# A change to a kernel

A Trainium2 kernel in Tile. Each change is traced through the code before it is run; then its result is given, and at the end why.

## The inputs

From the reference program:

~~~python
D_MODEL = 1024
BATCH = 1
SEQ = 512
DEPTH = 1
DEC_BATCH = 8
DEC_SEQ = 4
PAST_LEN = 4096
PAGE_SIZE = 128
SSD_INNER = D_MODEL
SSD_HEAD_DIM = 64
SSD_HEADS = SSD_INNER // SSD_HEAD_DIM
SSD_GROUPS = 2
SSD_STATE = 64
SSD_CONV = 4
SSD_CONV_CH = SSD_INNER + 2 * SSD_GROUPS * SSD_STATE
MLSTM_INNER = D_MODEL
MLSTM_HEADS = 4
MLSTM_HEAD_DIM = MLSTM_INNER // MLSTM_HEADS
CHUNK = 128
D_FF = ((8 * D_MODEL // 3 + 255) // 256) * 256
FFN_CONV = 3
IN_SPLITS = (SSD_INNER, SSD_CONV_CH, SSD_HEADS, MLSTM_INNER, MLSTM_INNER, MLSTM_INNER,
             2 * MLSTM_HEADS, MLSTM_INNER, 2 * D_MODEL)
N_IN = SSD_INNER + SSD_CONV_CH + SSD_HEADS + 4 * MLSTM_INNER + 2 * MLSTM_HEADS + 2 * D_MODEL
ALPHA = (2 * DEPTH) ** 0.25
BETA = (8 * DEPTH) ** -0.25
EPS = 1e-5
kernel_name = "hybrid_ssd_mlstm_convffn_step"
_first_inputs = setup_inputs
_narrow_inputs = setup_inputs
~~~

The reference program's inputs, by name, type and shape:

~~~text
x_prompt: float32 [1, 512, 1024]
x_sample: float32 [8, 4, 1024]
state_ssd: float32 [1, 8, 16, 64, 64]
state_ssd_conv: float32 [1, 8, 3, 1280]
state_mlstm_c: float32 [1, 8, 4, 256, 256]
state_mlstm_n: float32 [1, 8, 4, 256]
state_mlstm_m: float32 [1, 8, 4]
state_ffn_conv: float32 [1, 8, 2, 5632]
w_in: float32 [1, 1024, 8472]
ssd_conv_w: float32 [1, 4, 1280]
ssd_conv_b: float32 [1, 1280]
ssd_dt_bias: float32 [1, 16]
ssd_a_log: float32 [1, 16]
ssd_d: float32 [1, 16]
ssd_norm_w: float32 [1, 1024]
mlstm_gate_b: float32 [1, 8]
mlstm_norm_w: float32 [1, 1024]
w_branch_a: float32 [1, 1024, 1024]
w_branch_b: float32 [1, 1024, 1024]
w_out: float32 [1, 1024, 1024]
ln1_g: float32 [1, 1024]
ln1_b: float32 [1, 1024]
ffn_w_up: float32 [1, 1024, 5632]
ffn_conv_w: float32 [1, 3, 5632]
ffn_conv_b: float32 [1, 5632]
ffn_w_down: float32 [1, 2816, 1024]
ln2_g: float32 [1, 1024]
ln2_b: float32 [1, 1024]
~~~

## The kernel

This version passes the check below. Parts that the changes do not touch are left out, as marked.

~~~python
from contextlib import ExitStack
import concourse.bass as bass
import concourse.tile as tile
from concourse import mybir
from concourse._compat import with_exitstack
F32 = mybir.dt.float32
F32R = mybir.dt.float32r
BF16 = mybir.dt.bfloat16
AF = mybir.ActivationFunctionType
ALU = mybir.AluOpType
PSUM = bass.MemoryType.PSUM
T = 544
TP = 512
HF = ((0, 272), (272, 544))
NB = 8
DFF = 2816
NF = DFF // 128
ALPHA = 2.0 ** 0.25
EPS = 1e-5
BIG = 2.0 ** 100
_P = {}
_n = 0
for _name, _w in (
    ("rb", 1), ("cw", 40), ("cb", 10), ("dd", 8), ("nw", 8), ("mw", 8),
    ("g1", 8), ("b1", 8), ("g2", 8), ("b2", 8), ("fw", 132), ("fb", 44),
    ("arow", 1), ("m0", 8),
):
    _P[_name] = (_n, _n + _w)
    _n += _w
NPRM = _n
_C = {}
_n = 0
for _name, _w in (
    ("ident", 128), ("tri", 128), ("tri32", 32), ("mean", 128), ("ones", 128), ("bm", 8),
    ("bmq", 256), ("sgn", 1), ("sela", 16), ("selm", 4), ("selg", 128), ("m8", 8), ("g2", 2),
    ("rg", 64),
):
    _C[_name] = (_n, _n + _w)
    _n += _w
NCON = _n
@with_exitstack
def hybrid_step(ctx: ExitStack, tc: tile.TileContext, h):
    nc = tc.nc
    V, S, G, PE = nc.vector, nc.scalar, nc.gpsimd, nc.tensor
    con = ctx.enter_context(tc.tile_pool(name="con", bufs=1))
    wp = ctx.enter_context(tc.tile_pool(name="wp", bufs=2))
    kt = ctx.enter_context(tc.tile_pool(name="kt", bufs=1))
    pmm = ctx.enter_context(tc.tile_pool(name="pmm", bufs=4, space=PSUM))
    pms = ctx.enter_context(tc.tile_pool(name="pms", bufs=4, space=PSUM))
    def xt(name, dt=F32R):
        return kt.tile([128, T], dt, tag="x", name=name, bufs=16)
    def yt(shape, name, dt=F32):
        return kt.tile(shape, dt, tag="y", name=name, bufs=32)
    def qt(shape, name, dt=F32):
        return kt.tile(shape, dt, tag="q", name=name, bufs=12)
    def mm_ps(name="mm"):
        return pmm.tile([128, 512], F32, tag="mm", name=name)
    def ps(name="ps"):
        return pms.tile([128, 512], F32, tag="ps", name=name)
    def split(hi, lo, src, scale=None):
        if scale is None:
            S.copy(hi, src)
            V.tensor_sub(lo, src, hi.bitcast(F32))
        else:
            S.activation(hi, src, AF.Copy, scale=scale)
            V.scalar_tensor_tensor(lo, src, scale, hi.bitcast(F32), ALU.mult, ALU.subtract)
    def w_tiles():
        raw = wp.tile([128, 1024], F32, tag="raw", name="wraw", bufs=3)
        wh = wp.tile([128, 1024], F32R, tag="wh", name="wh", bufs=2)
        wl = wp.tile([128, 1024], F32R, tag="wl", name="wl", bufs=2)
        return raw, wh, wl
    def load_w(src, n=1024):
        with tc.high_priority(offset=1000000):
            return load_w_(src, n)
    def load_w_(src, n):
        raw, wh, wl = w_tiles()
        nc.sync.dma_start(out=raw[:, :n], in_=src)
        split(wh[:, :n], wl[:, :n], raw[:, :n])
        return wh, wl
    def gemm_k(psl, w0, w1, x, first, last, halves=(0, 1)):
        xh, xl = x
        for p, hf in zip(psl, halves):
            a, b = HF[hf]
            PE.matmul(p[:, :272], w0, xh[:, a:b], start=first, stop=False)
            PE.matmul(p[:, :272], w0, xl[:, a:b], start=False, stop=False)
        for p, hf in zip(psl, halves):
            a, b = HF[hf]
            PE.matmul(p[:, :272], w1, xh[:, a:b], start=False, stop=last)
    def gemm(srcs, X, halves=(0, 1)):
        if not isinstance(srcs, list):
            srcs = [(srcs, 8)]
        psl = [mm_ps() for _ in halves]
        kk = 0
        for src, nk in srcs:
            wh, wl = load_w(src, nk * 128)
            for k in range(nk):
                c = slice(k * 128, k * 128 + 128)
                gemm_k(psl, wh[:, c], wl[:, c], X[kk], kk == 0, kk == len(X) - 1, halves)
                kk += 1
        return psl
    epsc = con.tile([128, 3], F32, name="epsc")
    V.memset(epsc[:, 0:1], EPS)
    V.memset(epsc[:, 1:2], -0.5)
    V.memset(epsc[:, 2:3], 4 * EPS)
    warm = yt([128, 128], "warm", BF16)
    V.memset(warm, 1.0)
    S.copy(warm[:, 0:1], epsc[:, 0:1])
    pwarm = ps("pwarm")
    for i in range(36):
        PE.matmul(pwarm[:, 0:128], warm, warm, start=True, stop=True)
    X = []
    psf = [[mm_ps(), mm_ps()] for _ in range(2)] + [[ps(), ps()] for _ in range(2)]
    prm = con.tile([128, NPRM], F32, name="prm")
    cst = con.tile([128, NCON], F32, name="cst")
    for k2 in range(4):
        raw, wh, wl = w_tiles()
        for k in (2 * k2, 2 * k2 + 1):
            c = slice((k % 2) * 512, (k % 2) * 512 + 512)
            xr = yt([128, T], "xraw")
            nc.sync.dma_start(out=xr, in_=h["xT"][k])
            nc.scalar.dma_start(out=raw[:, c], in_=h["w0"][k])
            X.append((xt("xh"), xt("xl")))
            split(X[k][0], X[k][1], xr)
            split(wh[:, c], wl[:, c], raw[:, c])
            for i in range(4):
                d = slice((k % 2) * 512 + i * 128, (k % 2) * 512 + i * 128 + 128)
                gemm_k(psf[i], wh[:, d], wl[:, d], X[k], k == 0, k == 7)
    nc.scalar.dma_start(out=prm, in_=h["prm"])
    nc.scalar.dma_start(out=cst, in_=h["cst"])
    def P(name, i=None, n=1):
        a, b = _P[name]
        return prm[:, a:b] if i is None else prm[:, a + i : a + i + n]
    def C(name):
        a, b = _C[name]
        return cst[:, a:b]
    ident = C("ident")
    sela = con.tile([64, 16], F32R, name="sela")
    V.tensor_copy(sela, C("sela")[0:64])
    selw = con.tile([64, 4], F32R, name="selw")
    V.tensor_copy(selw, C("selm")[0:64])
    selm = con.tile([64, 4], F32R, name="selm")
    V.tensor_scalar(selm, C("selm")[0:64], -1.0, None, ALU.mult)
    identb = con.tile([128, 128], BF16, name="identb")
    V.tensor_copy(identb, ident)
    mneg = con.tile([128, 4, 128], BF16, name="mneg")
    V.tensor_scalar(
        mneg, C("tri").unsqueeze(1).to_broadcast([128, 4, 128]), BIG, -BIG, ALU.mult, ALU.add
    )
    mneg32 = con.tile([128, 16, 32], BF16, name="mneg32")
    V.memset(mneg32, 0.0)
    V.tensor_scalar(
        mneg32[0:32], C("tri32")[0:32].unsqueeze(1).to_broadcast([32, 16, 32]), BIG, -BIG,
        ALU.mult, ALU.add,
    )
    w1 = h["w1"]
    OFF = dict(z=0, xs=8, q=15, k=23, v=31, o=39, ga=47, gb=55)
    mixp = ExitStack()
    big = mixp.enter_context(tc.tile_pool(name="big", bufs=1))
    work = mixp.enter_context(tc.tile_pool(name="work", bufs=1))
    def w2(shape, name, dt=F32):
        return work.tile(shape, dt, tag="w2", name=name, bufs=5)
    def w4(shape, name, dt=F32):
        return work.tile(shape, dt, tag="w4", name=name, bufs=3)
    def tiny(shape, name, dt=F32):
        return work.tile(shape, dt, tag="tiny", name=name, bufs=6)
    tm = big.tile([128, 5, 128], F32, name="tm")
    mHL = big.tile([64, T], F32R, name="mHL")
    wHL = big.tile([64, T], F32R, name="wHL")
    wcb = big.tile([128, 4, 12], F32, name="wcb")
    wse = big.tile([32, 4], F32, name="wse")
    dend = big.tile([32, 16], F32, name="dend")
    mo = big.tile([36, 9], F32, name="mo")
    smp = big.tile([128, 24, 32], F32, name="smp")
    def hl(dst, src, a):
        n = a.stop - a.start
        G.memset(dst.bitcast(F32), 0.0)
        S.copy(dst[0:n], src[a])
        (V if a.start else G).tensor_sub(dst[32 : 32 + n], src[a], dst[0:n].bitcast(F32))
    R = slice(32, 36)
    def row(n, name):
        return qt([n, T], name)
    rmask = row(36, "rmask")
    nc.scalar.dma_start(out=rmask, in_=h["rmask"])
    u = row(68, "u")
    for p, (a, b) in zip(psf[0], HF):
        V.tensor_scalar(
            u[:, a:b], p[0:68, :272], P("rb")[0:68], C("sgn")[0:68], ALU.add, ALU.mult
        )
    ea, w_, lw, z0 = (row(36, n) for n in ("ea", "w_", "lw", "z0"))
# ... lines 190 to 192 left out
    S.activation(ea, ea, AF.Exp, scale=-1.0)
    V.tensor_scalar(w_, ea, 1.0, None, ALU.add)
    S.activation(lw, w_, AF.Ln)
    V.scalar_tensor_tensor(w_, w_, -1.0, ea, ALU.add, ALU.subtract)
    V.tensor_scalar(ea, ea, -0.5, 1.0, ALU.mult, ALU.add)
    V.tensor_mul(w_, w_, ea)
    V.scalar_tensor_tensor(w_, u[0:36], 0.0, w_, ALU.max, ALU.subtract)
# ... lines 200 to 208 left out
    acs = row(16, "acs")
    V.tensor_tensor_scan(acs, rmask[0:16], dtar[0:16], 0.0, ALU.mult, ALU.add)
    ecs = row(16, "ecs")
    S.activation(ecs, acs, AF.Exp)
    V.tensor_scalar(rt[64:80], acs, -1.0, None, ALU.mult)
    aHL = qt([64, T], "aHL", F32R)
    hl(aHL, acs, slice(0, 16))
    eHL = qt([64, T], "eHL", F32R)
    hl(eHL, ecs, slice(0, 16))
    lf, bcu, gr = ea, w_, u
    V.tensor_scalar(lf[R], sp[R], -1.0, None, ALU.mult)
    V.tensor_tensor_scan(bcu[R], rmask[R], lf[R], 0.0, ALU.mult, ALU.add)
    V.tensor_copy(gr[R], u[64:68])
    V.tensor_sub(gr[R], gr[R], bcu[R])
# ... lines 223 to 227 left out
    mrow, mt, mp, wi = lw, ea, w_, z0
    V.tensor_tensor_scan(mrow[R], z0[R], gr[R], 0.0, ALU.add, ALU.max)
    hl(mHL, mrow, R)
    V.tensor_add(mt[R], bcu[R], mrow[R])
    V.tensor_scalar(mp[R, 0:128], mrow[R, 0:128], -1.0, None, ALU.mult)
    V.tensor_sub(
        mp[R, 128:512].rearrange("p (c t) -> p c t", c=3),
# ... lines 235 to 246 left out
    V.tensor_copy(mo[R, 1:9], mt[R, 515:544:4])
    nc.gpsimd.dma_start(out=h["o_m"], in_=mo[R])
    wb = tiny([36, 4, 12], "wb")
    id4 = ident[R, R].unsqueeze(2)
# ... lines 251 to 256 left out
    pw = ps("pw")
    PE.matmul(pw[:, 0:48], C("ones")[R], wb[R].rearrange("p h e -> p (h e)"), start=True, stop=True)
    V.tensor_copy(wcb, pw[:, 0:48].rearrange("p (h e) -> p h e", h=4))
    ws = tiny([128, 32], "ws")
# ... lines 261 to 287 left out
    xs = [yt([128, T], "xs") for _ in range(8)]
    def conv(j, psl):
        raw = yt([128, 571], "craw")
        G.memset(raw[:, 0:3], 0.0)
        rs_ = raw[:, 515:571].rearrange("p (b i) -> p b i", b=8)
        G.tensor_copy(rs_[:, :, 0:3], hist[:, j])
        with tc.high_priority(offset=1000000):
            S.copy(raw[:, 3:275], psl[0][:, :272])
            S.copy(raw[:, 275:515], psl[1][:, :240])
            S.copy(rs_[:, :, 3:7], psl[1][:, 240:272].rearrange("p (b i) -> p b i", b=8))
        G.tensor_copy(cvo[:, j, 0:3], raw[:, 512:515])
        G.tensor_copy(cvo[:, j, 3:27].rearrange("p (b i) -> p b i", b=8), rs_[:, :, 4:7])
# ... lines 300 to 303 left out
        for t in range(1, 3):
            V.scalar_tensor_tensor(
                acc[:, 0:568], raw[:, t : t + 568], P("cw", 4 * j + t), acc[:, 0:568],
                ALU.mult, ALU.add,
            )
        dst = bt if j == 8 else ct if j == 9 else xs[j]
        V.scalar_tensor_tensor(
            dst[:, 0:512], raw[:, 3:515], P("cw", 4 * j + 3), acc[:, 0:512], ALU.mult, ALU.add
# ... lines 312 to 325 left out
    SM = slice(512, 544)
# ... lines 327 to 393 left out
        py = ps("py")
# ... lines 395 to 440 left out
        V.tensor_copy(on, C("ones")[0:64])
# ... lines 442 to 448 left out
        PE.matmul(p3, identb, mneg32, start=False, stop=True)
# ... lines 450 to 534 left out
        py = ps("py")
# ... lines 536 to 546 left out
    def qkv_head(hd):
        out = []
        for s in range(3):
            for d in range(2):
                j = 2 * hd + d
                psl = gemm(w1[OFF["qkv"[s]] + j], X)
                t_ = qt([128, T], "qkv"[s])
                for p, (a, b) in zip(psl, HF):
                    S.copy(t_[:, a:b], p[:, :272])
                G.tensor_copy(smp[:, 8 * s + j], t_[:, SM])
                out.append(t_)
        return out[0:2], out[2:4], out[4:6]
    heads = [qkv_head(hd) for hd in range(2)]
    sq = yt([128, T], "sqsum")
    Y = []
    for j in range(8):
        psl = gemm(w1[OFF["z"] + j], X)
# ... lines 564 to 575 left out
        split(yh, yl, xs[j], scale=P("nw", j))
        Y.append((yh, yl))
    rsa = big.tile([128, T], F32, name="rsa")
# ... lines 579 to 582 left out
    S.activation(rsa, rsa, AF.Exp, scale=-0.5)
# ... lines 584 to 598 left out
    def mlstm_head(hd, q, k, v):
        pwm = ps("pwm")
        p3 = pwm.rearrange("p (c t) -> p c t", c=4)
        PE.matmul(p3, identb, mneg, start=True, stop=False)
# ... lines 603 to 609 left out
        for c in range(4):
            tk = slice(c * 128, c * 128 + 128)
            for d in range(2):
                PE.matmul(pss[:, tk], k[d][:, tk], q[d][:, tk], start=d == 0, stop=d == 1)
# ... lines 614 to 620 left out
        for z in range(2):
            pv, pk = ps("pv"), ps("pk")
            for t_, p in ((v, pv), (k, pk)):
                for c in range(2):
                    for d in range(2):
                        o = c * 256 + d * 128
                        s = (2 * z + c) * 128
                        PE.transpose(p[:, o : o + 128], t_[d][:, s : s + 128], ident)
            S.copy(v1[:, 2 * z : 2 * z + 2, 0:256], pv.rearrange("p (c e) -> p c e", c=2))
            for c in range(2):
                V.tensor_scalar(
# ... lines 632 to 635 left out
        PE.matmul(
            pw, selw[0:36, hd : hd + 1].to_broadcast([36, 128]), wHL[0:36, 0:512], start=True, stop=True
        )
        for d in range(2):
            V.tensor_mul(q[d][:, 128:512], q[d][:, 128:512], pw[:, 128:512])
        num = w4([128, 4, 257], "num")
        ss = tiny([128, 4], "ss")
        cm = None
        for c in range(4):
            tk = slice(c * 128, c * 128 + 128)
            pn = ps("pn")
            PE.matmul(pn[:, 0:257], sw[:, c], v1[:, c, 0:257], start=True, stop=c == 0)
            if c:
                for d in range(2):
                    PE.matmul(pn[:, 0:257], q[d][:, tk], cm[:, d], start=False, stop=d == 1)
            S.activation(num[:, c, 0:256], pn[:, 0:256], AF.Square, accum_out=ss[:, c : c + 1])
            S.copy(num[:, c], pn[:, 0:257])
            cn = w2([128, 2, 257], "cmat")
            for d in range(2):
                pc = ps("pc")
                PE.matmul(
                    pc[:, 0:257], kw[:, c, d * 128 : d * 128 + 128], v1[:, c, 0:257], start=True, stop=True
                )
                if c:
                    V.scalar_tensor_tensor(
                        cn[:, d], cm[:, d], wcb[:, hd, c : c + 1], pc[:, 0:257], ALU.mult, ALU.add
                    )
                else:
                    V.tensor_copy(cn[:, d], pc[:, 0:257])
            cm = cn
        nc.gpsimd.dma_start(out=h["o_cp"][:, hd], in_=cm)
        rr = normalise(num, 128, tm[:, 0:4, 96 + hd], ss, 4)
        for c in range(4):
            V.tensor_scalar(num[:, c, 0:256], num[:, c, 0:256], rr[:, c : c + 1], None, ALU.mult)
        for d in range(2):
            ph = ps("ph")
            for c in range(4):
                PE.transpose(
                    ph[:, c * 128 : c * 128 + 128], num[:, c, d * 128 : d * 128 + 128], ident
                )
            S.copy(hmt[2 * hd + d][:, 0:512], ph)
    def mlstm_samples():
        tmc = tm[0:32, 4]
        pwm = ps("pwm")
        p3 = pwm[:, 0:128].rearrange("p (h t) -> p h t", h=4)
        PE.matmul(p3, identb, mneg32[:, 0:4], start=True, stop=False)
        for hd in range(4):
            PE.matmul(
                p3[:, hd], selm[0:36, hd : hd + 1].to_broadcast([36, 128]), mHL[0:36, SM],
                start=False, stop=hd == 3,
            )
        wt = tiny([32, 4, 32], "wts")
# ... lines 688 to 704 left out
        for z in range(2):
            pv, pk = ps("pv"), ps("pk")
            for j in range(4):
                PE.transpose(pv[0:32, j * 128 : j * 128 + 128], smp[:, 16 + 4 * z + j], ident)
                PE.transpose(pk[0:32, j * 128 : j * 128 + 128], smp[:, 8 + 4 * z + j], ident)
            S.copy(v1[:, 2 * z : 2 * z + 2, 0:256], pv[0:32].rearrange("p (h e) -> p h e", h=2))
            kw = w2([32, 2, 256], "kws")
            for i in range(2):
# ... lines 713 to 716 left out
            o = kst[:, 2 * z : 2 * z + 2]
            S.copy(o[0:32], kw)
            S.copy(o[64:96], kw)
            V.tensor_sub(o[32:64], kw, o[0:32].bitcast(F32))
            V.tensor_sub(o[96:128], kw, o[0:32].bitcast(F32))
        vst = w4([128, 4, 258], "vst", F32R)
        S.copy(vst[0:32], v1)
        S.copy(vst[32:64], v1)
        V.tensor_sub(vst[64:96], v1, vst[0:32].bitcast(F32))
        V.tensor_sub(vst[96:128], v1, vst[0:32].bitcast(F32))
        pw = ps("pw")
        for hd in range(4):
            PE.matmul(
                pw[:, hd * 32 : hd * 32 + 32], selw[0:36, hd : hd + 1].to_broadcast([36, 128]),
                wHL[0:36, SM], start=True, stop=True,
            )
        qs = w2([128, 4, 2, 32], "qs")
# ... lines 734 to 737 left out
        qp = [w2([128, 4, 2, 32], "qp", F32R) for _ in range(2)]
        split(qp[0], qp[1], qs)
        nums = [w2([32, 2, 257], "nums") for _ in range(2)]
        ss = tiny([128, 4], "ss")
        bmq = C("bmq").rearrange("p (b t) -> p b t", b=8)
        for hd in range(4):
            qm = []
            for d in range(2):
                t_ = qt([128, 576], "qm", F32R)
                G.memset(t_[:, 512:576].bitcast(F32), 0.0)
                o = t_[:, 0:512].rearrange("p (b a t) -> p b a t", b=8, a=2)
                for part in range(2):
# ... lines 750 to 752 left out
                    )
                qm.append(t_)
            pi = ps("pi")
            for b in range(8):
                c0 = qt([128, 2, 258], "c0")
                nc.sync.dma_start(out=c0, in_=h["c0"][hd, b])
                ch, cl = qt([128, 2, 258], "c0h", F32R), qt([128, 2, 258], "c0l", F32R)
                split(ch, cl, c0)
                for d in range(2):
                    for m_ in (ch, cl):
                        PE.matmul(
                            pi[:, 0:258], qm[d][:, 64 * b : 64 * b + 128], m_[:, d],
                            start=b == 0 and d == 0 and m_ is ch, stop=b == 7 and d == 1 and m_ is cl,
                        )
                if b == 0:
                    PE.matmul(pi[0:32, 0:257], sw[:, hd], v1[:, hd, 0:257], start=False, stop=False)
                vm = qt([128, 258], "vm", F32R)
                S.activation(vm, vst[:, hd].bitcast(F32), AF.Copy, scale=C("bm")[:, b : b + 1])
                for d in range(2):
                    pc = ps("pc")
                    PE.matmul(
                        pc[:, 0:258], kst[:, hd, d * 128 : d * 128 + 128], vm, start=True, stop=True
                    )
                    V.scalar_tensor_tensor(
                        c0[:, d], c0[:, d], wcb[:, hd, 4 + b : 5 + b], pc[:, 0:258], ALU.mult, ALU.add
                    )
                nc.gpsimd.dma_start(out=h["o_cs"][hd, b], in_=c0)
            it = w2([32, 257], "it")
            S.copy(it, pi[32:64, 0:257])
            num = nums[hd // 2][:, hd % 2]
            V.tensor_add(num, pi[0:32, 0:257], it)
            S.activation(it[:, 0:256], num[:, 0:256], AF.Square, accum_out=ss[0:32, hd : hd + 1])
        for z in range(2):
            rr = normalise(nums[z], 32, tmc[:, 96 + 2 * z : 98 + 2 * z], ss[:, 2 * z : 2 * z + 2], 2)
            for i in range(2):
                o = nums[z][:, i, 0:256]
                V.tensor_scalar(o, o, rr[0:32, i : i + 1], None, ALU.mult)
        ph = ps("ph")
        for hd in range(4):
            for d in range(2):
                j = 2 * hd + d
                PE.transpose(
                    ph[:, j * 32 : j * 32 + 32], nums[hd // 2][:, hd % 2, d * 128 : d * 128 + 128], ident[0:32, 0:32]
                )
        for j in range(8):
            V.tensor_copy(hmt[j][:, SM], ph[:, j * 32 : j * 32 + 32])
    for hd in range(4):
        mlstm_head(hd, *heads[hd])
        if hd < 2:
            heads.append(qkv_head(hd + 2))
    mlstm_samples()
    av = []
    for j in range(8):
        pg = gemm(w1[OFF["ga"] + j], X)
        t_ = yt([128, T], "av")
        for p, (a, b) in zip(pg, HF):
            S.activation(t_[:, a:b], p[:, :272], AF.Tanh, scale=0.5)
        V.scalar_tensor_tensor(t_, t_, 1.0, rsa, ALU.add, ALU.mult)
        pa = gemm(h["wa"][j], Y)
        for p, (a, b) in zip(pa, HF):
            V.tensor_mul(t_[:, a:b], t_[:, a:b], p[:, :272])
        av.append(t_)
    H = []
    for j in range(8):
        psl = gemm(w1[OFF["o"] + j], X)
        t_ = qt([128, T], "og")
        for p, (a, b) in zip(psl, HF):
            S.activation(t_[:, a:b], p[:, :272], AF.Tanh, scale=0.5)
        V.scalar_tensor_tensor(hmt[j], t_, 1.0, hmt[j], ALU.add, ALU.mult)
        V.tensor_scalar(hmt[j], hmt[j], P("mw", j), None, ALU.mult)
        hh, hl_ = yt([128, T], "hh", F32R), yt([128, T], "hl", F32R)
        split(hh, hl_, hmt[j], scale=0.5)
        H.append((hh, hl_))
    M = []
    for j in range(8):
        pg = gemm(w1[OFF["gb"] + j], X)
        t_ = qt([128, T], "gb")
        for p, (a, b) in zip(pg, HF):
            last_tanh = S.activation(t_[:, a:b], p[:, :272], AF.Tanh, scale=0.5)
        pb = gemm(h["wb"][j], H)
        for p, (a, b) in zip(pb, HF):
            V.scalar_tensor_tensor(t_[:, a:b], t_[:, a:b], 1.0, p[:, :272], ALU.add, ALU.mult)
        V.tensor_add(t_, t_, av[j])
        mh, ml = yt([128, T], "mh", F32R), yt([128, T], "ml", F32R)
        split(mh, ml, t_, scale=0.5)
        M.append((mh, ml))
    mixp.close()
    ffn = ExitStack()
    fp = ffn.enter_context(tc.tile_pool(name="fp", bufs=1))
    def ft(shape, name):
        return fp.tile(shape, F32, tag="fw", name=name, bufs=12)
    def lt(name, bufs):
        return fp.tile([128, 272], F32, tag=name, name=name, bufs=bufs)
    table = "natural_log_exp_and_others"
    class Norm:
        def __init__(self, r, hf, g, b, emit):
            self.r = [t[:, slice(*HF[hf])] for t in r]
            self.hf, self.g, self.b, self.emit = hf, g, b, emit
            self.sum, self.sq = lt("lsum", 1), lt("lsqs", 1)
        def tile(self, k):
            if k == 0:
                G.tensor_copy(self.sum, self.r[0])
            elif k < 7:
                G.tensor_add(self.sum, self.sum, self.r[k])
            else:
                self.last()
        def off_centre(self, k):
            V.scalar_tensor_tensor(self.r[k], self.c, -1.0 / 896.0, self.r[k], ALU.mult, ALU.add)
        def centre(self):
            self.c = ps("pcen")[:, :272]
            PE.matmul(self.c, C("ones"), self.sum, start=True, stop=True)
            for k in range(7):
                self.off_centre(k)
                s = self.sq if k == 0 else lt("lsq", 2)
                S.activation(s, self.r[k], AF.Square)
                if k:
                    G.tensor_add(self.sq, self.sq, s)
        def last(self):
            d = self.r[7]
            self.off_centre(7)
            s = lt("lsq", 2)
            S.activation(s, d, AF.Square)
            self.dl, self.va = ps("pdel")[:, :272], ps("pvar")[:, :272]
            PE.matmul(self.dl, C("mean"), d, start=True, stop=True)
            PE.matmul(self.va, C("mean"), self.sq, start=True, stop=False)
            PE.matmul(self.va, C("mean"), s, start=False, stop=True)
        def finish(self):
            rs = lt("lrs", 1)
            S.activation(rs, self.dl, AF.Square)
            V.tensor_sub(rs, self.va, rs)
            S.activation(rs, rs, AF.Ln, bias=epsc[:, 0:1])
            S.activation(rs, rs, AF.Exp, scale=-0.5)
            for k in range(8):
                V.tensor_sub(self.r[k], self.r[k], self.dl)
            for k in range(8):
                V.scalar_tensor_tensor(
                    self.r[k], self.r[k], P(self.g, k), rs, ALU.mult, ALU.mult
                )
                self.emit(k, self.hf, self.r[k], P(self.b, k))
    xres = [yt([128, T], "xres") for _ in range(8)]
    for k in range(8):
        nc.gpsimd.dma_start(out=xres[k], in_=h["xT"][k])
    X1 = [(xt("x1h"), xt("x1l")) for _ in range(8)]
    def emit1(k, hf, x, b):
        hi, lo = (t[:, slice(*HF[hf])] for t in X1[k])
        S.activation(hi, x, AF.Identity, bias=b)
        V.scalar_tensor_tensor(lo, x, b, hi.bitcast(F32), ALU.add, ALU.subtract)
    def wo(ln, j):
        (p,) = gemm(h["wo"][j], M, (ln.hf,))
        V.scalar_tensor_tensor(ln.r[j], ln.r[j], ALPHA, p[:, :272], ALU.mult, ALU.add)
        ln.tile(j)
    with tc.issue_after(last_tanh.ins):
        S.preload_act_table_set(table)
    ln = [Norm(xres, hf, "g1", "b1", emit1) for hf in range(2)]
    for j in range(7):
        wo(ln[0], j)
    ln[0].centre()
    wo(ln[0], 7)
    for j in range(2):
        wo(ln[1], j)
    ln[0].finish()
    for j in range(2, 7):
        wo(ln[1], j)
    fh = fp.tile([128, 44, 8, 2], F32, name="fh")
    nc.gpsimd.dma_start(out=fh, in_=h["fconv"])
    fo = fp.tile([128, 44, 18], F32, name="fo")
    def up_raw(j):
        raw = ft([128, 562], "fraw")
        G.memset(raw[:, 0:2], 0.0)
        G.tensor_copy(raw[:, 514:562].rearrange("p (b i) -> p b i", b=8)[:, :, 0:2], fh[:, j])
        return raw
    def up_a(raw, p):
        S.copy(raw[:, 2:274], p[:, :272])
    def up_b(raw, p, j):
        rs_ = raw[:, 514:562].rearrange("p (b i) -> p b i", b=8)
        S.copy(raw[:, 274:514], p[:, :240])
        S.copy(rs_[:, :, 2:6], p[:, 240:272].rearrange("p (b i) -> p b i", b=8))
        G.tensor_copy(fo[:, j, 0:2], raw[:, 512:514])
        G.tensor_copy(fo[:, j, 2:18].rearrange("p (b i) -> p b i", b=8), rs_[:, :, 4:6])
        acc = ft([128, 562], "facc")
        S.activation(
            acc[:, 0:560], raw[:, 0:560], AF.Identity, bias=P("fb", j), scale=P("fw", 3 * j)
        )
        for t in range(1, 3):
            V.scalar_tensor_tensor(
                acc[:, 0:560], raw[:, t : t + 560], P("fw", 3 * j + t), acc[:, 0:560], ALU.mult, ALU.add
            )
        return acc
    HS = []
    def up_out(gate, val):
        ins = S.activation(gate[:, 0:560], gate[:, 0:560], AF.Silu)
        hp = ft([128, T], "hp")
        V.tensor_mul(hp[:, 0:512], gate[:, 0:512], val[:, 0:512])
        sv = [x[:, 514:562].rearrange("p (b i) -> p b i", b=8)[:, :, 0:4] for x in (gate, val)]
        V.tensor_mul(hp[:, 512:544].rearrange("p (b i) -> p b i", b=8), sv[0], sv[1])
        new = qt if len(HS) < 6 else yt
        hi, lo = new([128, T], "fh_", F32R), new([128, T], "fl_", F32R)
        split(hi, lo, hp)
        HS.append((hi, lo))
        return ins
    NA = 3
    raws = {}
    ln[1].centre()
    wo(ln[1], 7)
    for f in range(NA):
        for j in (f, f + NF):
            raws[j] = up_raw(j)
            up_a(raws[j], gemm(h["wu"][j], X1, (0,))[0])
        if f == 0:
            ln[1].finish()
    for f in range(NF):
        accs = []
        for j in (f, f + NF):
            if f < NA:
                accs.append(up_b(raws[j], gemm(h["wu"][j], X1, (1,))[0], j))
            else:
                psl = gemm(h["wu"][j], X1)
                raw = up_raw(j)
                up_a(raw, psl[0])
                accs.append(up_b(raw, psl[1], j))
        last_silu = up_out(*accs)
    nc.gpsimd.dma_start(out=h["o_fconv"], in_=fo)
    r2 = [ft([128, T], "r2") for _ in range(8)]
    def emit2(k, hf, x, b):
        S.activation(x, x, AF.Identity, bias=b)
        nc.sync.dma_start(out=h["o_y"][k, :, slice(*HF[hf])], in_=x)
    def down(ln, j):
        srcs = [(h["wd"][j, :, 0:1024], 8), (h["wd"][j, :, 1024:2048], 8), (h["wd"][j, :, 2048:2816], 6)]
        (p,) = gemm(srcs, HS, (ln.hf,))
        for t, y in ((X1[j][0], p[:, :272]), (X1[j][1], ln.r[j])):
            x = t[:, slice(*HF[ln.hf])].bitcast(F32)
            V.scalar_tensor_tensor(ln.r[j], x, ALPHA, y, ALU.mult, ALU.add)
        ln.tile(j)
    with tc.issue_after(last_silu.ins):
        S.preload_act_table_set(table)
    ln = [Norm(r2, hf, "g2", "b2", emit2) for hf in range(2)]
    for i in range(2):
        for j in range(8):
            if j == 7:
                ln[i].centre()
            down(ln[i], j)
            if i == 1 and j == 0:
                ln[0].finish()
    ln[1].finish()
    ffn.close()
def _constants():
    import numpy as np
    c = np.zeros((128, NCON), np.float32)
    def put(name, a):
        lo, hi = _C[name]
        a = np.asarray(a, np.float32)
        assert a.shape[1] == hi - lo, name
        c[: a.shape[0], lo:hi] = a
    i = np.arange(128)
    e = np.arange(16)
    s = np.arange(32)
    put("ident", np.eye(128))
    put("tri", i[:, None] <= i[None, :])
    put("tri32", (s[:, None] // 4 == s[None, :] // 4) & (s[:, None] <= s[None, :]))
    put("mean", np.full((128, 128), 1.0 / 1024.0))
    put("ones", np.ones((128, 128)))
    put("bm", (i[:, None] % 32) // 4 == np.arange(8)[None, :])
    put("bmq", np.broadcast_to((np.arange(8)[:, None] == s[None, :] // 4).reshape(1, 256), (128, 256)))
    put("sela", i[:64, None] % 32 == e[None, :])
    put("selm", i[:64, None] % 32 == np.arange(4)[None, :])
    put("selg", e[:, None] // 8 == i[None, :] // 64)
    put("m8", e[:, None] % 8 == np.arange(8)[None, :])
    put("g2", e[:, None] // 8 == np.arange(2)[None, :])
    put("rg", i[:, None] % 64 == np.arange(64)[None, :])
    sg = np.ones((68, 1))
    sg[32:36] = -1.0
    put("sgn", sg)
    return c
_OUTS = {
    "o_y": (8, 128, 544), "o_hp": (128, 8, 64), "o_hs": (8, 128, 8, 64), "o_sconv": (128, 10, 27),
    "o_cp": (128, 4, 2, 257), "o_cs": (4, 8, 128, 2, 258), "o_m": (4, 9), "o_fconv": (128, 44, 18),
}
def kernel(**inputs):
    import numpy as np
    import concourse.bacc as _bacc
    import concourse.tile as _tile
    from concourse.bass_utils import run_bass_kernel_spmd as _run
    a = {k: np.asarray(v) for k, v in inputs.items()}
    f32 = np.float32
    def blocks(w):
        K, N = w.shape
        return np.ascontiguousarray(
            w.reshape(K // 128, 128, N // 128, 128).transpose(2, 1, 0, 3).reshape(N // 128, 128, K)
        )
    def chan(v):
        return v.reshape(-1, 128).T
    d = {}
    x = np.concatenate([a["x_prompt"].reshape(512, 1024), a["x_sample"].reshape(32, 1024)], 0)
    d["xT"] = np.ascontiguousarray(x.T.reshape(8, 128, 544))
    w = a["w_in"][0]
    cuts = np.cumsum([0, 1024, 1280, 16, 1024, 1024, 1024, 8, 1024, 2048])
# ... lines 1049 to 1060 left out
    d["wb"] = blocks(a["w_branch_b"][0])
    d["wo"] = blocks(a["w_out"][0])
    d["wu"] = blocks(a["ffn_w_up"][0])
    d["wd"] = blocks(a["ffn_w_down"][0])
    prm = np.zeros((128, NPRM), f32)
    def put(name, val):
        lo, hi = _P[name]
        prm[: val.shape[0], lo:hi] = val
# ... lines 1069 to 1077 left out
    put("mw", chan(a["mlstm_norm_w"][0]))
    put("g1", chan(a["ln1_g"][0]))
    put("b1", chan(a["ln1_b"][0]))
    put("g2", chan(a["ln2_g"][0]))
    put("b2", chan(a["ln2_b"][0]))
    put("fw", a["ffn_conv_w"][0].reshape(3, 44, 128).transpose(2, 1, 0).reshape(128, 132))
    put("fb", chan(a["ffn_conv_b"][0]))
    put("arow", a["ssd_a_log"][0][:, None])
    m0 = np.zeros((36, 8), f32)
    m0[32:36] = a["state_mlstm_m"][0].T
    put("m0", m0)
    d["prm"] = prm
    d["cst"] = _constants()
    rmask = np.ones((36, 544), f32)
    rmask[:, 0:512:128] = 0.0
    rmask[:, 512::4] = 0.0
# ... lines 1094 to 1102 left out
    d["c0"] = np.ascontiguousarray(cn.reshape(8, 4, 2, 128, 258).transpose(1, 0, 3, 2, 4))
    e = np.arange(64)[:, None, None]
    m = np.arange(128)[None, None, :]
    d["selp"] = (e % 32 == 8 * (m // 64) + np.arange(8)[None, :, None]).astype(f32)
    nc = _bacc.Bacc("TRN2", target_bir_lowering=False, num_devices=1)
    arrays, hd = {}, {}
    for name, arr in d.items():
        arrays[f"in_{name}"] = arr
        hd[name] = nc.dram_tensor(f"in_{name}", arr.shape, F32, kind="ExternalInput").ap()
    for name, shape in _OUTS.items():
        hd[name] = nc.dram_tensor(f"out_{name}", shape, F32, kind="ExternalOutput").ap()
    with _tile.TileContext(nc, schedule_with_timeline_sim=True) as tc:
        hybrid_step(tc, hd)
    r = _run(nc, [arrays], core_ids=[0]).results[0]
# ... lines 1117 to 1133 left out
    outs = (y_p, y_s, ssd_p, ssd_s, sc_p, sc_s, cp[..., :256], cs[..., :256], cp[..., 256], cs[..., 256],
            m_p, m_s, fc_p, fc_s)
    return tuple(np.ascontiguousarray(t) for t in outs)
~~~

## The check

Each version is built for the chip and then run in the instruction-level simulator with its race detector on. The run must end, and the outputs must be finite and agree with the reference within bounds. A version can fail by a data race, a semaphore race, a deadlock, NaN or inf, wrong values, a read of memory that it has not written, or a refusal by the build. The simulator fills memory that was never written with NaN and refuses most reads of bytes that still belong to an earlier tile. Tile gives a tile its slot at its first write; tiles of one tag take their slots in the order in which the code first writes them, while other ready work may be reordered; a deadlock over slots is found when the kernel is built.

## Change 1, to the kernel above

~~~diff
--- before.py
+++ after.py
@@ -1,4 +1,4 @@
-from contextlib import ExitStack
+from contextlib import ExitStack, contextmanager
 import concourse.bass as bass
 import concourse.tile as tile
 from concourse import mybir
@@ -69,13 +69,26 @@
         wh = wp.tile([128, 1024], F32R, tag="wh", name="wh", bufs=2)
         wl = wp.tile([128, 1024], F32R, tag="wl", name="wl", bufs=2)
         return raw, wh, wl
-    def load_w(src, n=1024):
+    side = []
+    def load_w(src, n=1024, share=False):
         with tc.high_priority(offset=1000000):
-            return load_w_(src, n)
-    def load_w_(src, n):
+            out = load_w_(src, n, share)
+        if side and next(side[0], None) is None:
+            side.pop(0)
+        return out
+    @contextmanager
+    def behind_weights():
+        with tc.issue_after(last_split[0].ins), tc.issue_after(last_split[1].ins):
+            yield
+    last_split = [None, None]
+    def load_w_(src, n, share):
         raw, wh, wl = w_tiles()
         nc.sync.dma_start(out=raw[:, :n], in_=src)
-        split(wh[:, :n], wl[:, :n], raw[:, :n])
+        last_split[0] = S.copy(wh[:, :n], raw[:, :n])
+        m = 640 if share else n
+        last_split[1] = V.tensor_sub(wl[:, :m], raw[:, :m], wh[:, :m].bitcast(F32))
+        if m < n:
+            G.tensor_sub(wl[:, m:n], raw[:, m:n], wh[:, m:n].bitcast(F32))
         return wh, wl
     def gemm_k(psl, w0, w1, x, first, last, halves=(0, 1)):
         xh, xl = x
@@ -86,13 +99,13 @@
         for p, hf in zip(psl, halves):
             a, b = HF[hf]
             PE.matmul(p[:, :272], w1, xh[:, a:b], start=False, stop=last)
-    def gemm(srcs, X, halves=(0, 1)):
+    def gemm(srcs, X, halves=(0, 1), share=False):
         if not isinstance(srcs, list):
             srcs = [(srcs, 8)]
         psl = [mm_ps() for _ in halves]
         kk = 0
         for src, nk in srcs:
-            wh, wl = load_w(src, nk * 128)
+            wh, wl = load_w(src, nk * 128, share)
             for k in range(nk):
                 c = slice(k * 128, k * 128 + 128)
                 gemm_k(psl, wh[:, c], wl[:, c], X[kk], kk == 0, kk == len(X) - 1, halves)
@@ -823,6 +836,9 @@
         hh, hl_ = yt([128, T], "hh", F32R), yt([128, T], "hl", F32R)
         split(hh, hl_, hmt[j], scale=0.5)
         H.append((hh, hl_))
+    xres = [qt([128, T], "xres") for _ in range(8)]
+    for k in range(8):
+        nc.gpsimd.dma_start(out=xres[k], in_=h["xT"][k])
     M = []
     for j in range(8):
         pg = gemm(w1[OFF["gb"] + j], X)
@@ -845,74 +861,103 @@
         return fp.tile([128, 272], F32, tag=name, name=name, bufs=bufs)
     table = "natural_log_exp_and_others"
     class Norm:
+        N0 = 6
         def __init__(self, r, hf, g, b, emit):
             self.r = [t[:, slice(*HF[hf])] for t in r]
             self.hf, self.g, self.b, self.emit = hf, g, b, emit
             self.sum, self.sq = lt("lsum", 1), lt("lsqs", 1)
-        def tile(self, k):
-            if k == 0:
-                G.tensor_copy(self.sum, self.r[0])
-            elif k < 7:
-                G.tensor_add(self.sum, self.sum, self.r[k])
+        def before(self, k):
+            if k >= self.N0:
+                V.scalar_tensor_tensor(self.r[k], self.r[k], ALPHA, self.neg, ALU.mult, ALU.add)
+        def tile(self, k, p):
+            if k < self.N0:
+                V.scalar_tensor_tensor(self.r[k], self.r[k], ALPHA, p, ALU.mult, ALU.add)
+                if k == 0:
+                    G.tensor_copy(self.sum, self.r[0])
+                else:
+                    G.tensor_add(self.sum, self.sum, self.r[k])
+                if k == self.N0 - 1:
+                    self.centre()
             else:
-                self.last()
-        def off_centre(self, k):
-            V.scalar_tensor_tensor(self.r[k], self.c, -1.0 / 896.0, self.r[k], ALU.mult, ALU.add)
+                V.tensor_add(self.r[k], self.r[k], p)
+                self.late(k)
         def centre(self):
-            self.c = ps("pcen")[:, :272]
-            PE.matmul(self.c, C("ones"), self.sum, start=True, stop=True)
-            for k in range(7):
-                self.off_centre(k)
+            c = ps("pcen")[:, :272]
+            PE.matmul(c, C("ones"), self.sum, start=True, stop=True)
+            self.neg = self.sum
+            V.tensor_scalar(self.neg, c, -1.0 / (128 * self.N0), None, ALU.mult)
+            for k in range(self.N0):
+                V.tensor_add(self.r[k], self.r[k], self.neg)
                 s = self.sq if k == 0 else lt("lsq", 2)
                 S.activation(s, self.r[k], AF.Square)
                 if k:
                     G.tensor_add(self.sq, self.sq, s)
-        def last(self):
-            d = self.r[7]
-            self.off_centre(7)
+        def late(self, k):
             s = lt("lsq", 2)
-            S.activation(s, d, AF.Square)
-            self.dl, self.va = ps("pdel")[:, :272], ps("pvar")[:, :272]
-            PE.matmul(self.dl, C("mean"), d, start=True, stop=True)
-            PE.matmul(self.va, C("mean"), self.sq, start=True, stop=False)
-            PE.matmul(self.va, C("mean"), s, start=False, stop=True)
-        def finish(self):
-            rs = lt("lrs", 1)
+            S.activation(s, self.r[k], AF.Square)
+            first, last = k == self.N0, k == 7
+            if first:
+                self.dl, self.va = ps("pdel")[:, :272], ps("pvar")[:, :272]
+                PE.matmul(self.va, C("mean"), self.sq, start=True, stop=False)
+            PE.matmul(self.dl, C("mean"), self.r[k], start=first, stop=last)
+            PE.matmul(self.va, C("mean"), s, start=False, stop=last)
+        def finish(self, n):
+            dl, rs = self.neg, lt("lrs", 1)
+            S.copy(dl, self.dl)
             S.activation(rs, self.dl, AF.Square)
             V.tensor_sub(rs, self.va, rs)
             S.activation(rs, rs, AF.Ln, bias=epsc[:, 0:1])
             S.activation(rs, rs, AF.Exp, scale=-0.5)
             for k in range(8):
-                V.tensor_sub(self.r[k], self.r[k], self.dl)
+                if k < 5:
+                    V.tensor_sub(self.r[k], self.r[k], self.dl)
+                else:
+                    G.tensor_sub(self.r[k], self.r[k], dl)
+                if k == 4:
+                    yield 1
             for k in range(8):
+                if k % n == 0:
+                    yield 1
                 V.scalar_tensor_tensor(
                     self.r[k], self.r[k], P(self.g, k), rs, ALU.mult, ALU.mult
                 )
                 self.emit(k, self.hf, self.r[k], P(self.b, k))
-    xres = [yt([128, T], "xres") for _ in range(8)]
-    for k in range(8):
-        nc.gpsimd.dma_start(out=xres[k], in_=h["xT"][k])
+        def finish_aside(self, n=2):
+            def pieces():
+                it = self.finish(n)
+                while True:
+                    with behind_weights():
+                        if next(it, None) is None:
+                            return
+                    yield 1
+            side.append(pieces())
+        def finish_now(self):
+            for _ in self.finish(8):
+                pass
+    JW, JD = 4, 5
     X1 = [(xt("x1h"), xt("x1l")) for _ in range(8)]
     def emit1(k, hf, x, b):
         hi, lo = (t[:, slice(*HF[hf])] for t in X1[k])
         S.activation(hi, x, AF.Identity, bias=b)
         V.scalar_tensor_tensor(lo, x, b, hi.bitcast(F32), ALU.add, ALU.subtract)
-    def wo(ln, j):
-        (p,) = gemm(h["wo"][j], M, (ln.hf,))
-        V.scalar_tensor_tensor(ln.r[j], ln.r[j], ALPHA, p[:, :272], ALU.mult, ALU.add)
-        ln.tile(j)
+    def in_order(product, ln, n):
+        for j in range(n):
+            product(ln, j)
+        for j in range(n, 8):
+            product(ln[:1], j)
+        ln[0].finish_aside()
+        for j in range(n, 8):
+            product(ln[1:], j)
+    def wo(lns, j):
+        for ln in lns:
+            ln.before(j)
+        psl = gemm(h["wo"][j], M, [ln.hf for ln in lns], len(lns) == 1)
+        for ln, p in zip(lns, psl):
+            ln.tile(j, p[:, :272])
     with tc.issue_after(last_tanh.ins):
         S.preload_act_table_set(table)
     ln = [Norm(xres, hf, "g1", "b1", emit1) for hf in range(2)]
-    for j in range(7):
-        wo(ln[0], j)
-    ln[0].centre()
-    wo(ln[0], 7)
-    for j in range(2):
-        wo(ln[1], j)
-    ln[0].finish()
-    for j in range(2, 7):
-        wo(ln[1], j)
+    in_order(wo, ln, JW)
     fh = fp.tile([128, 44, 8, 2], F32, name="fh")
     nc.gpsimd.dma_start(out=fh, in_=h["fconv"])
     fo = fp.tile([128, 44, 18], F32, name="fo")
@@ -952,19 +997,16 @@
         return ins
     NA = 3
     raws = {}
-    ln[1].centre()
-    wo(ln[1], 7)
+    ln[1].finish_aside()
     for f in range(NA):
         for j in (f, f + NF):
             raws[j] = up_raw(j)
-            up_a(raws[j], gemm(h["wu"][j], X1, (0,))[0])
-        if f == 0:
-            ln[1].finish()
+            up_a(raws[j], gemm(h["wu"][j], X1, (0,), True)[0])
     for f in range(NF):
         accs = []
         for j in (f, f + NF):
             if f < NA:
-                accs.append(up_b(raws[j], gemm(h["wu"][j], X1, (1,))[0], j))
+                accs.append(up_b(raws[j], gemm(h["wu"][j], X1, (1,), True)[0], j))
             else:
                 psl = gemm(h["wu"][j], X1)
                 raw = up_raw(j)
@@ -976,24 +1018,20 @@
     def emit2(k, hf, x, b):
         S.activation(x, x, AF.Identity, bias=b)
         nc.sync.dma_start(out=h["o_y"][k, :, slice(*HF[hf])], in_=x)
-    def down(ln, j):
+    def down(lns, j):
         srcs = [(h["wd"][j, :, 0:1024], 8), (h["wd"][j, :, 1024:2048], 8), (h["wd"][j, :, 2048:2816], 6)]
-        (p,) = gemm(srcs, HS, (ln.hf,))
-        for t, y in ((X1[j][0], p[:, :272]), (X1[j][1], ln.r[j])):
-            x = t[:, slice(*HF[ln.hf])].bitcast(F32)
-            V.scalar_tensor_tensor(ln.r[j], x, ALPHA, y, ALU.mult, ALU.add)
-        ln.tile(j)
+        for ln in lns:
+            x = [t[:, slice(*HF[ln.hf])].bitcast(F32) for t in X1[j]]
+            G.tensor_add(ln.r[j], x[0], x[1])
+            ln.before(j)
+        psl = gemm(srcs, HS, [ln.hf for ln in lns])
+        for ln, p in zip(lns, psl):
+            ln.tile(j, p[:, :272])
     with tc.issue_after(last_silu.ins):
         S.preload_act_table_set(table)
     ln = [Norm(r2, hf, "g2", "b2", emit2) for hf in range(2)]
-    for i in range(2):
-        for j in range(8):
-            if j == 7:
-                ln[i].centre()
-            down(ln[i], j)
-            if i == 1 and j == 0:
-                ln[0].finish()
-    ln[1].finish()
+    in_order(down, ln, JD)
+    ln[1].finish_now()
     ffn.close()
 def _constants():
     import numpy as np
~~~

### Trace

1. Hunks in diff order.
 - The import adds `contextmanager`.
 - `load_w` gains `side`, `share`, `last_split` and `behind_weights`. The low part of the split is cut at column 640 between VectorE and GpSimd (tags raw, wh, wl).
 - `gemm` passes `share`.
 - `xres` moves from tag "y" to tag "q" (12 slots), loaded before the M loop.
 - `Norm` is rewritten with `N0 = 6`, `before`, `late`, and a generator `finish` (tags lsum, lsqs, lsq, lrs; PSUM tag ps).
 - `finish_aside`, `finish_now` and `in_order` are new; `wo` takes a list.
 - The up phase drops the direct `centre`/`finish` calls and calls `ln[1].finish_aside()`.
 - `down` takes a list and adds the two X1 parts on GpSimd.

2. `load_w_`, with n=1024 and share: VectorE writes wl[0:640], GpSimd writes wl[640:1024]. All operands are SBUF, so GpSimd is legal here. `m < n` is false without share, so m = n and n = 768 (from `wd`) is covered entirely by VectorE. `down` never passes share. Every column of wl read by the matmuls is written. This closes.

3. `xres` in tag "q": 8 of 12 slots are held, and the eight "gb" tiles rotate through the other 4, each released after its split. HS later takes 12 "q" tiles. Eight of those wait for `xres` to be released by the first norm, whose instructions do not depend on HS. No cycle shows.

4. Engine legality in `Norm`. `self.neg` is the SBUF tile `self.sum`; `V.tensor_scalar(self.neg, c, ...)` reads PSUM on VectorE. In `finish`, GpSimd takes `dl`, the SBUF copy made by `S.copy(dl, self.dl)`, while VectorE reads `self.dl` in PSUM. The Trainium skill's PSUM page says GpSimd cannot touch PSUM, and no GpSimd operand here is in PSUM. `V.tensor_sub(rs, self.va, rs)` has one PSUM input.

5. PSUM groups: `dl` and `va` are separate ps tiles, hence separate banks. For k=6, `va` opens with `self.sq` (start=True), then adds s; for k=7 it adds and stops. `dl` starts at k=6 and stops at k=7. The accumulation is sound. Slots: pcen is released after centring, and pdel/pvar for two halves make 4 of 4 ps slots.

6. Does `lsum` with one buffer block? In the joint trips, `ln[0].tile(0)` writes its sum, then `ln[1].tile(0)` wants the slot. The first sum serves on as `neg` and `dl` until GpSimd's subtractions at k=5..7 of `ln[0].finish`. So the second copy waits until then. Does ln[0]'s finish need the second sum? It needs ln[0]'s products and the weight splits of later loads. Those loads need wh/wl released by matmuls, whose PSUM tiles are evacuated for j<6 by `V.scalar_tensor_tensor(self.r[k], ..., p, ...)`, which does not read the sum. With other ready work allowed past the waiting copy, no printed line closes a cycle.

7. Now the side generator, counted by hand. `finish(2)` yields once after the subtraction k=4, then at k=0, 2, 4, 6 of the second loop: five yields. Calls of `next`:
 - 1st: statistics and subtractions 0..4.
 - 2nd: subtractions 5..7.
 - 3rd: emits 0, 1.
 - 4th: emits 2, 3.
 - 5th: emits 4, 5.
 - 6th: emits 6, 7 and ends, so the entry is popped.
 Six `load_w` calls are needed, since `if side and next(side[0], None) is None` advances one piece per load.

8. How many loads stand between `ln[0].finish_aside()` and the first reader of X1? `in_order(wo, ln, JW)` with JW = 4 runs `for j in range(n, 8): product(ln[1:], j)`, that is j = 4, 5, 6, 7. Each `wo` passes a single source with nk=8, hence one `load_w`. That is four loads and four pieces. X1[0..3] half 0 have been emitted; X1[4..7] have not.

9. Does something drain the rest before the up products? After `in_order` come the `fh` DMA, the function definitions, and `ln[1].finish_aside()`, which only appends a second generator. Then f=0, j=0: `raws[j] = up_raw(j)`, then `gemm(h["wu"][j], X1, (0,), True)`. Its one `load_w` runs piece 5, emitting X1[4] and X1[5]. It then returns, and the loop `for k in range(nk)` issues `gemm_k(..., X[kk], ...)` for k=0..7, half 0.
 At k=6 the matmul reads `xh[:, 0:272]` of X1[6], then its low part, then X1[7]. The only writer of these is `emit1`, called for k=6, 7 in piece 6. That piece runs in the `load_w` of the next product, j=22, which comes later in the code.

10. Could Tile order that write first? Dependencies come from the order of tracing: at the matmul, X1[6] has no earlier write, so there is no read-after-write edge. The tile has not even a slot, because a slot comes at the first write. Tag "x" has 16 slots, which X filled; the bytes behind them are X's. The later emit only becomes a write after the read. Nothing in `behind_weights` helps, since it orders emits behind a split, never ahead of a matmul. The read is therefore of an unwritten tile, on every schedule.

11. Does the second half repeat it? Piece 6 of ln[0] is taken by j=22, so ln[1] gets loads 3..6 of the first up loop: four pieces again. The first product of half 1 (f=0, j=0) advances piece 5 and then reads X1[6][:, 272:544] and X1[7], unwritten until the following load. It is the same fault a second time.

12. The `down` phase: JD = 5 leaves j = 5, 6, 7 for ln[1:], with three loads each, nine loads for six pieces, so ln[0] drains. `finish_now` uses n=8 and runs all pieces at once. Nothing later reads r2 before its emit. `G.tensor_add(ln.r[j], x[0], x[1])` writes r2 before `before` reads it. This phase closes.

13. Weighing: the slot wait of step 6 shows no cycle. The certain fault is step 9: six pieces are needed, five have run when the first up product is issued, and X1[6] and X1[7] of half 0 are read before any write. The forecast is that the version fails by a read of unwritten tile memory.

Verdict before the run: it reads memory that it has not written, or goes out of bounds (chance of passing: 4 in 100).

### Result

The version read memory that it had not written, or went out of bounds.

~~~text
RuntimeError: Attempt to read data for sbuf tensor x1h_7663 (id: 800) accessed memory that's potentially conflicting with
  - xl_338 (line 51, id: 42)
~~~

## Trying a fix

Steps 7 to 10 found this: X1[6] and X1[7] are read before `emit1` writes them. The tile `x1h_7663` is such an unwritten one, and `xl_338` is the X tile still on those bytes. Four loads must carry all of ln[0]'s pieces; that also frees six up loads for ln[1].

~~~diff
--- before.py
+++ after.py
@@ -946,5 +946,5 @@
         for j in range(n, 8):
             product(ln[:1], j)
-        ln[0].finish_aside()
+        ln[0].finish_aside(4)
         for j in range(n, 8):
             product(ln[1:], j)
~~~

With n=4 the generator yields at subtraction 4 and at k=0 and 4, so four calls end it, in the loads of j=4 to 7. The six first up loads then run ln[1]'s six pieces before half 1 is read. In `down`, nine loads cover four pieces. No tile is added. The remaining risk is the single `lsum` slot: the second sum waits for piece 2 of ln[0], which needs nothing from that sum. A fault hidden so far is possible but less likely. Chance of passing: 85 in 100.

The patched version passed the check.

The pass bears out that four pieces fit the four loads (not run on a chip). The patch cures the fault: every emit of `X1` is traced before its readers. It gives up the finer interleaving of `ln[0]`, four emits behind one split, also in `down`, where nine loads had room for six pieces. "Four loads must carry all" is too strong: `JW = 2` would give six loads, or a drain after the last loop would do.

## Why change 1 failed

The deciding rule is that Tile takes its dependencies in the order of tracing: a read is ordered only after writes traced before it. The original kernel called `ln[0].finish()` whole, after `wo(ln[1], 1)` and so ahead of the up products, and `ln[1].finish()` before the half 1 ones.

A run on a chip would be wrong too (not run): by the code the matmul would take stale `X` data as `X1`, giving wrong values.

The trace in hindsight. The forecast of the trace was right, and steps 7 to 9 decided it. Recounted, the five yields, the four loads and j=22 all hold.

The result confirms the remark of step 10 that the bytes belong to X. The slot doubt of step 6 is settled for the patched version, which keeps the single `lsum` slot and passed. The second fault of step 11 was not reached by the failing run. Its count of four `ln[1]` pieces in the first up loop holds for that version; in the patched version all six up loads belong to `ln[1]`, and its six pieces end there. No verdict rested on left-out lines.

To carry over. Where work is cut into generator pieces that advance once per weight load, count the yields plus one, with the pieces still left in any generator queued ahead, against the loads traced before the first reader of the results. The load of the reader's own product counts, since `load_w` advances a piece before `gemm_k` is traced. Also look for a drain ahead of that reader.
